# A change to a kernel

A Trainium2 kernel in Tile for eight cores. Each change is traced through the code before it is run; then its result is given, and at the end why.

## The inputs

From the reference program:

~~~python
D_MODEL = 1024
BATCH = 1
SEQ = 1024
DEPTH = 1
BRANCH_WIDTH = D_MODEL // 2
N_BRANCH = 3
FOX_HEAD_DIM = 64
FOX_HEADS = BRANCH_WIDTH // FOX_HEAD_DIM
FOX_BLOCK = 128
FOX_FORGET_BIAS = 2.0
ML_HEADS = 4
ML_DV = BRANCH_WIDTH // ML_HEADS
ML_DQK = ML_DV // 2
ML_CONV = 4
ML_CHUNK = 128
HG_HEADS = 4
HG_DV = BRANCH_WIDTH // HG_HEADS
HG_DK = 128
HG_CHUNK = 64
N_EXPERTS = 64
N_GROUPS = 8
TOPK_GROUPS = 4
TOP_K = 8
D_FF_EXPERT = D_MODEL // 4
D_FF_SHARED = D_MODEL // 4
ROUTE_SCALE = 2.5
MOE_BLOCK = 256
EPS = 1e-6
IN_SPLITS = (
    FOX_HEADS * FOX_HEAD_DIM, FOX_HEADS * FOX_HEAD_DIM, FOX_HEADS * FOX_HEAD_DIM, FOX_HEADS,
    2 * ML_HEADS * ML_DQK, ML_HEADS * ML_DV, ML_HEADS, ML_HEADS, ML_HEADS * ML_DV,
    HG_HEADS * HG_DK, HG_HEADS * HG_DK, HG_HEADS * HG_DV, HG_HEADS * HG_DV,
    N_BRANCH * D_MODEL,
)
kernel_name = "hybrid_fox_mlstm_hgrn2_moe_adaln"
~~~

The reference program's inputs, by name, type and shape, before any split over the cores:

~~~text
x: bfloat16 [1, 1024, 1024]
c: bfloat16 [1, 1024]
ada_w: bfloat16 [1, 1024, 6144]
ada_b: bfloat16 [1, 6144]
norm1_g: bfloat16 [1, 1024]
norm2_g: bfloat16 [1, 1024]
w_in: bfloat16 [1, 1024, 8208]
fox_bf: bfloat16 [1, 8]
fox_q_g: bfloat16 [1, 64]
fox_k_g: bfloat16 [1, 64]
mlstm_conv: bfloat16 [1, 4, 512]
mlstm_bi: bfloat16 [1, 4]
mlstm_bf: bfloat16 [1, 4]
mlstm_norm_g: bfloat16 [1, 512]
hgrn_lower_bounds: bfloat16 [1, 512]
hgrn_norm_g: bfloat16 [1, 512]
w_branch: bfloat16 [1, 3, 512, 1024]
w_out: bfloat16 [1, 1024, 1024]
router_w: bfloat16 [1, 1024, 64]
router_bias: bfloat16 [1, 64]
exp_w1: bfloat16 [1, 64, 1024, 256]
exp_w3: bfloat16 [1, 64, 1024, 256]
exp_w2: bfloat16 [1, 64, 256, 1024]
sh_w1: bfloat16 [1, 1024, 256]
sh_w3: bfloat16 [1, 1024, 256]
sh_w2: bfloat16 [1, 256, 1024]
~~~

## The kernel

This version passes the check below. Parts that the changes do not touch are left out, as marked.

~~~python
import contextlib
import numpy as np
import ml_dtypes
import concourse.bass as bass
import concourse.tile as tile
from concourse import mybir
from concourse.kernels.custom_comms.mesh import (
    tile_mesh_allgather_device,
    tile_mesh_alltoall_device,
    tile_mesh_reducescatter_device,
)
F32 = mybir.dt.float32
BF = mybir.dt.bfloat16
F16 = mybir.dt.float16
I32 = mybir.dt.int32
U32 = mybir.dt.uint32
U16 = mybir.dt.uint16
AF = mybir.ActivationFunctionType
OP = mybir.AluOpType
AX = mybir.AxisListType
RG = [list(range(8))]
EPS = 1e-6
NEG = -1e30
O_FQ, O_FK, O_FV, O_FF = 0, 512, 1024, 1536
O_MQ, O_MK, O_MV, O_MI, O_MF, O_MO = 1544, 1800, 2056, 2568, 2572, 2576
O_HF, O_HQ, O_HI, O_HG, O_G = 3088, 3600, 4112, 4624, 5136
NB = 15
NB_MIN = 13
LEVELS = (64, 32, 16, 8, 4, 2, 1)
def input_shard_spec():
    return {}
def _consts():
    s = np.arange(128)
    S, T = s[:, None], s[None, :]
    bf = ml_dtypes.bfloat16
    eye = np.eye(128, dtype=np.float32)
    masks = np.zeros((128, 6, 32), dtype=np.uint16)
    p, q = s[:, None] % 32, np.arange(32)[None, :]
    for i, h in enumerate(LEVELS[2:]):
        masks[:, i, :] = (p // (2 * h) == q // (2 * h)) & ((p // h) % 2 == 0) & ((q // h) % 2 == 1)
    masks[:, 5, :] = p == q
    B = np.zeros((128, 9, 128), dtype=np.float32)
# ... lines 43 to 54 left out
    return {
        "eyef": eye, "eyeb": eye.astype(bf), "masks": masks, "bmat": B.astype(np.float16),
        "negT": neg, "neg": np.ascontiguousarray(neg.T), "tri": (S <= T).astype(np.float32),
        "iota": np.tile(np.repeat(s.astype(np.float16), 16), (128, 1)), "tris": (S < T).astype(bf),
        "moec": np.concatenate([
            np.arange(8)[None, :] * 128 + S + 1.0, np.tile(128 * (7.0 - np.arange(8)), (128, 1)), np.tile(128 * np.arange(8) + 1.0, (128, 1)),
            1025.0 + S, np.tile(np.arange(64) + 0.0, (128, 1))], axis=1).astype(np.float32),
        "oh24": np.concatenate([onehot] * 3, axis=0).astype(bf), "bd": bd,
    }
def kernel(tc, ins, outs):
# ... lines 65 to 67 left out
    C = {k: nc.inline_tensor(v, name="cst_" + k) for k, v in _consts().items()}
    V, A, T, G, S = nc.vector, nc.scalar, nc.tensor, nc.gpsimd, nc.sync
    def dma(o, i):
        S.dma_start(out=o, in_=i)
    def kp(ap):
        return ap.rearrange("(k p) c -> p k c", p=128)
    x = ins["x"][0]
    w_in = kp(ins["w_in"][0])
    es = contextlib.ExitStack()
    with es:
# ... lines 78 to 80 left out
        drp = es.enter_context(tc.tile_pool(name="drp", bufs=1, space=bass.MemoryType.DRAM))
        h2d = drp.tile([1024, 1024], BF, name="h2d")
        yd = drp.tile([1152, 1024], BF, name="yd")
        md = drp.tile([3, 8, 128], F32, name="md")
        def psA(shape, dt=F32, name="pA"):
            return psp.tile(shape, dt, name=name, tag="A", bufs=2)
        def psP(shape, dt=F32, name="pP"):
            return psp.tile(shape, dt, name=name, tag="P", bufs=2)
        def psS(shape, dt=F32, name="pS"):
            return psp.tile(shape, dt, name=name, tag="S", bufs=2)
        def ct(name, shape, dt):
            t = cst.tile(shape, dt, name="c_" + name)
            dma(t[:], C[name][:])
            return t
        hp = contextlib.ExitStack()
        head = hp.enter_context(tc.sbuf_pool(name="head", bufs=1))
        wk = hp.enter_context(tc.sbuf_pool(name="wk", bufs=2))
        xo = head.tile([128, 1024], BF, name="xo")
        dma(xo[:], x[bass.ds(pid * 128, 128), :])
        cond_b = cst.tile([128, 8], BF, name="cond_b")
# ... lines 101 to 103 left out
        adab_t = cst.tile([128, 6], BF, name="adab_t")
        adat = per.tile([128, 6, 8, 128], BF, name="adat", tag="AD")
# ... lines 106 to 109 left out
        n1 = cst.tile([128, 8], BF, name="n1")
        dma(n1[:], ins["norm1_g"][0].rearrange("(k p) -> p k", p=128))
        eps = cst.tile([128, 1], F32, name="eps")
        V.memset(eps[:], EPS)
        one = cst.tile([128, 1], F32, name="one")
        V.memset(one[:], 1.0)
        onesb = cst.tile([128, 128], BF, name="onesb")
        V.memset(onesb[:], 1.0)
        onesf = cst.tile([128, 128], F32, name="onesf")
        V.memset(onesf[:], 1.0)
        wv = per.tile([128, 8, 451], BF, name="wv", tag="SW")
        wqg = per.tile([128, 8192], BF, name="wqg", tag="WO")
        xs = head.tile([128, 514], F32, name="xs")
        WVC = (O_FV, O_MV, O_HI, O_MO, O_HG)
# ... lines 124 to 128 left out
        cs = cst.tile([128, 8], F32, name="cs")
        A.activation(cs[:], cond_b[:], AF.Exp, scale=-1.0)
        junk = wk.tile([128, 1024], BF, name="junk", bufs=1)
        ss = cst.tile([128, 1], F32, name="ss")
        A.activation(junk[:], xo[:], AF.Square, accum_out=ss[:])
        A.activation(ss[:], ss[:], AF.Ln, bias=eps[:], scale=1.0 / 1024)
        A.activation(ss[:], ss[:], AF.Exp, scale=-0.5)
        V.tensor_scalar(cs[:], cs[:], 1.0, None, OP.add)
        V.reciprocal(cs[:], cs[:])
        cond = cst.tile([128, 8], BF, name="cond")
        V.tensor_tensor(cond[:], cs[:], cond_b[:], OP.mult)
        xn = wk.tile([128, 1024], BF, name="xn", tag="t2", bufs=3)
        V.tensor_scalar(xn[:], xo[:], ss[:], None, OP.mult)
        pt = psA([128, 8, 128], BF)
        for k in range(8):
            T.transpose(pt[:, k, :], xn[:, k * 128:(k + 1) * 128], eyeb[:])
        V.tensor_copy(xs[:, 0:512].bitcast(BF), pt[:].rearrange("p a b -> p (a b)"))
        modown = cst.tile([128, 6], F32, name="modown")
        modB = cst.tile([128, 8, 4], F32, name="modB")
        def mods(js, dst):
            for i, j in enumerate(js):
                pm = psA([128, 1])
                for k in range(8):
                    T.matmul(pm[:], lhsT=adaw[j][:, k, :], rhs=cond[:, k:k + 1], start=(k == 0), stop=(k == 7))
                V.tensor_tensor(dst[:, i:i + 1], pm[:], adab_t[:, j:j + 1], OP.add)
        mods((0, 1), xs[:, 512:514])
        xTo = per.tile([128, 8, 128], BF, name="xTo", tag="xTo")
# ... lines 156 to 173 left out
        gb_b = cst.tile([128, 3], BF, name="gb_b")
# ... lines 175 to 177 left out
        fg_b = cst.tile([128, 1], BF, name="fg_b")
        dma(fg_b[0:64, :], ins["fox_q_g"].rearrange("a b -> b a"))
        dma(fg_b[64:128, :], ins["fox_k_g"].rearrange("a b -> b a"))
        cw_b = cst.tile([128, 4], BF, name="cw_b")
# ... lines 182 to 192 left out
        grow = cst.tile([128, 2, 64], BF, name="grow")
# ... lines 194 to 199 left out
        n2 = cst.tile([128, 8], BF, name="n2")
        dma(n2[:], ins["norm2_g"][0].rearrange("(k p) -> p k", p=128))
        rw_b = head.tile([128, 8, 64], BF, name="rw_b")
        dma(rw_b[:], kp(ins["router_w"][0]))
        rbias = per.tile([128, 64], BF, name="rbias")
# ... lines 205 to 207 left out
        wbr = per.tile([128, 12, 1024], BF, name="wbr", tag="big")
        for b in range(3):
            dma(wbr[:, b * 4:(b + 1) * 4, :], kp(ins["w_branch"][0, b]))
        zero = wk.tile([128, 1024], BF, name="zero", tag="t2", bufs=3)
        G.memset(zero[:], 0.0)
        dma(yd[:].rearrange("(a p) f -> p a f", p=128), zero[:].unsqueeze(1).to_broadcast([128, 9, 1024]))
        xg8 = head.tile([128, 8, 514], F32, name="xg8", tag="xE")
        tile_mesh_allgather_device(tc, xg8[:], xs[:], "R p f -> S p R f", replica_groups=RG)
        modA = xg8[:, :, 512:514]
        xnT = xg8[:, :, 0:512].bitcast(BF).rearrange("p r (k t) -> p r k t", k=8)
        a1 = cst.tile([128, 8], F32, name="a1")
        V.scalar_tensor_tensor(a1[:], modA[:, :, 1], 1.0, n1[:], OP.add, OP.mult)
        b1 = cst.tile([128, 8], F32, name="b1")
        V.tensor_copy(b1[:], modA[:, :, 0])
        hT = head.tile([128, 8, 1024], BF, name="hT", tag="hTX")
        for k in range(8):
# ... lines 224 to 226 left out
            else:
                V.tensor_scalar(hk, xnT[:, :, k, :], a1[:, k:k + 1], b1[:, k:k + 1], OP.mult, OP.add)
        def proj(w, c0, m, evac):
            for hf in range(2):
                p = psP([m, 512])
                for k in range(8):
                    T.matmul(p[:], lhsT=w[:, k, c0:c0 + m], rhs=hT[:, k, hf * 512:(hf + 1) * 512], start=(k == 0), stop=(k == 7))
                evac(slice(hf * 512, (hf + 1) * 512), p)
        vt = head.tile([128, 8, 3, 65], BF, name="vt")
        G.memset(vt[:, :, :, 64:65], 1.0)
        tk = head.tile([128, 8, 259], F32, name="tk", tag="tk")
# ... lines 238 to 248 left out
        kaug = head.tile([68, 1024], BF, name="kaug")
        qaug = head.tile([68, 1024], BF, name="qaug")
        G.memset(qaug[64:68, :], 1.0)
        G.memset(qaug[64:65, :], 0.0)
        zc = head.tile([128, 3, 8], F32, name="zc")
        V.tensor_tensor(zc[:], tk[:, :, 256:259].rearrange("p t c -> p c t"), gb_b[:].unsqueeze(2).to_broadcast([128, 3, 8]), OP.add)
        def logsig(dst, src, e):
            A.activation(e, src, AF.Abs)
            A.activation(e, e, AF.Exp, scale=-1.0)
            A.activation(e, e, AF.Ln, bias=one[:])
            V.scalar_tensor_tensor(dst, src, 0.0, e, OP.min, OP.subtract)
        lfc = head.tile([128, 3, 8], F32, name="lfc")
        ec = head.tile([128, 3, 8], F32, name="ec")
        logsig(lfc[:], zc[:], ec[:])
        lfh = head.tile([128, 8, 128], F32, name="lfh")
        eh = head.tile([128, 8, 128], F32, name="eh", tag="f4")
        logsig(lfh[:], tk[:, :, 128:256], eh[:])
        lhi = head.tile([128, 8, 128], F16, name="lhi")
        V.tensor_copy(lhi[:], lfh[:])
        qf = head.tile([128, 1024], BF, name="qf")
        proj(wq, 0, 128, lambda sl, p: V.tensor_copy(qf[:, sl], p[:]))
        fg = cst.tile([128, 1], F32, name="fg")
        V.tensor_scalar(fg[0:64, :], fg_b[0:64, :], 0.125, None, OP.mult)
        V.tensor_copy(fg[64:128, :], fg_b[64:128, :])
        fsq = wk.tile([128, 1024], BF, name="junk", bufs=1)
        V.tensor_tensor(fsq[:], qf[:], qf[:], OP.mult)
        frs = head.tile([128, 1024], F32, name="frs", tag="f4")
# ... lines 276 to 281 left out
        ktmp = wk.tile([128, 1024], BF, name="ktmp", tag="t2", bufs=3)
# ... lines 283 to 285 left out
        E = head.tile([128, 9, 1024], BF, name="E", tag="xE")
# ... lines 287 to 297 left out
        lpre = head.tile([128, 3, 8], F32, name="lpre")
        zer8 = cst.tile([128, 8], F32, name="zer8")
# ... lines 300 to 306 left out
        cum = head.tile([128, 3, 8], F32, name="cum")
        V.tensor_copy(cum[:], pc[:])
        p3 = head.tile([128, 8, 4], BF, name="p3")
        V.memset(p3[:], 1.0)
        r0 = head.tile([128, 8], F32, name="r0")
        V.tensor_scalar(r0[:], cum[:, 0, :], -1.0, None, OP.mult)
        for j in range(3):
            V.tensor_copy(p3[:, :, j + 1], r0[:])
# ... lines 315 to 320 left out
        g = head.tile([128, 8], F32, name="g")
# ... lines 322 to 324 left out
        gTr = head.tile([8, 128], F32, name="gTr")
        V.tensor_copy(gTr[:], pg[:])
        rT = head.tile([8, 128], F32, name="rT")
# ... lines 328 to 330 left out
        rmx = head.tile([1, 8], F32, name="rmx")
        V.tensor_copy(rmx[:], pmx[:])
        mrow = head.tile([1, 9], F32, name="mrow")
# ... lines 334 to 337 left out
        mcb = head.tile([128, 9], F32, name="mcb")
# ... lines 339 to 341 left out
        m8c = head.tile([8, 1], F32, name="m8c")
        V.tensor_copy(m8c[:], pm8[:])
        nMT = head.tile([8, 128], F32, name="nMT")
# ... lines 345 to 347 left out
        nMc = head.tile([128, 8], F32, name="nMc")
        V.tensor_copy(nMc[:], pM[:])
        gn3 = head.tile([128, 2, 3, 8], BF, name="gn3")
        gnr = head.tile([128, 2, 8], F32, name="gnr")
# ... lines 352 to 360 left out
        gn = head.tile([24, 2, 128], BF, name="gn")
        V.tensor_copy(gn[:], pgn[:])
        ex = head.tile([128, 4, 8], F32, name="ex")
# ... lines 364 to 368 left out
        kt = head.tile([128, 8, 128], BF, name="kt")
        kd = head.tile([128, 8, 128], F32, name="kd", tag="f4")
        V.tensor_tensor(kd[:], lfh[:], tk[:, :, 128:256], OP.subtract)
        A.activation(kt[:], kd[:], AF.Exp)
        kh = head.tile([128, 1024], BF, name="kh")
# ... lines 374 to 377 left out
        mpad = head.tile([128, 1032], BF, name="mpad")
        G.memset(mpad[:, 0:8], 0.0)
        proj(wq, 128, 128, lambda sl, p: V.tensor_copy(mpad[:, 8 + sl.start:8 + sl.stop], p[:]))
        qh = head.tile([128, 1024], BF, name="qh")
        proj(wh, 0, 128, lambda sl, p: V.tensor_copy(qh[:, sl], p[:]))
        cwd = head.tile([128, 4, 128], BF, name="cwd")
        cw = cst.tile([128, 4], F32, name="cw")
        G.tensor_copy(cw[:], cw_b[:])
        for j in range(4):
            G.tensor_scalar(cwd[:, j, :], eyeb[:], cw[:, j:j + 1], None, OP.mult)
        mqk = head.tile([128, 1024], BF, name="mqk")
        for hf in range(2):
# ... lines 390 to 395 left out
        sg = wk.tile([128, 1024], BF, name="sg", tag="t2", bufs=3)
        A.activation(sg[:], qh[:], AF.Sigmoid)
        V.tensor_tensor(qh[:], qh[:], sg[:], OP.mult)
        csg = wk.tile([128, 1024], BF, name="csg", tag="t2", bufs=3)
        A.activation(csg[:], mqk[:], AF.Sigmoid)
        V.tensor_tensor(mqk[:], mqk[:], csg[:], OP.mult)
        mk = head.tile([64, 1024], BF, name="mk")
        dma(mk[:], mqk[64:128, :])
        osg = head.tile([128, 8, 2, 64], F32, name="osg")
        A.activation(osg[:].rearrange("p a b c -> p a (b c)"), tk[:, :, 0:128], AF.Sigmoid)
        G.tensor_tensor(osg[:, :, 1, :], osg[:, :, 1, :], tk[:, :, 64:128], OP.mult)
        G.tensor_tensor(osg[:], osg[:], grow[:].unsqueeze(1).to_broadcast([128, 8, 2, 64]), OP.mult)
        mods(range(2, 6), modown[:, 2:6])
        tile_mesh_allgather_device(tc, modB[:], modown[:, 2:6], "R p f -> S p R f", replica_groups=RG)
        ks = E[:, 8, :]
        V.tensor_tensor(ks, kh[:], ks, OP.mult)
        decl = head.tile([128, 8, 1], F32, name="decl")
# ... lines 413 to 418 left out
        st = head.tile([128, 64], F32, name="st")
        V.memset(st[:], 0.0)
        stbs = [None]
        kw = head.tile([128, 8, 64], BF, name="kw")
        pkm = psA([128, 8, 64], BF)
        for t in range(8):
            T.transpose(pkm[:, t, :], mqk[64:128, t * 128:(t + 1) * 128], eyeb[64:128, 64:128])
        V.scalar_tensor_tensor(kw[:], pkm[:], 0.125, win.unsqueeze(2).to_broadcast([128, 8, 64]), OP.mult, OP.mult)
        ms = head.tile([64, 65], F32, name="ms")
        V.memset(ms[:], 0.0)
        msb = [None]
        nmx = head.tile([128, 8], F32, name="nmx")
        nmb = head.tile([128, 8], BF, name="nmb")
        for i in range(8):
            ps = psS([128, 1024])
            n = (i + 1) * 128
            for c0 in range(0, n, 512):
                c1 = min(n, c0 + 512)
                last = c1 == n
                T.matmul(ps[:, c0:c1], lhsT=qaug[:, i * 128:(i + 1) * 128], rhs=kaug[:, c0:c1], start=True, stop=not last)
                if last:
                    T.matmul(ps[:, n - 128:n], lhsT=eyeb[:], rhs=neg[:], start=False, stop=True)
            V.tensor_reduce(nmx[:, i:i + 1], ps[:, 0:n], axis=AX.X, op=OP.max, negate=True)
        for t in range(7):
            pu = psA([128, 64])
            T.matmul(pu[:], lhsT=kst[:, t, :], rhs=vt[:, t, 2, 0:64], start=True, stop=True)
            V.scalar_tensor_tensor(st[:], st[:], decl[:, t, :], pu[:], OP.mult, OP.add)
            sb = head.tile([128, 64], BF, name="stb%d" % t)
            G.tensor_copy(sb[:], st[:])
            stbs.append(sb)
        gsnd = head.tile([128, 8, 3, 128], BF, name="gsnd", tag="gs")
        for i in range(3):
            def ev_g(sl, p, i=i):
                A.activation(gsnd[:, sl.start // 128:sl.stop // 128, i, :], p[:].rearrange("p (s t) -> p s t", t=128), AF.Sigmoid)
            proj(wgt, i * 128, 128, ev_g)
        gT = per.tile([128, 24, 128], BF, name="gT", tag="gT")
# ... lines 455 to 460 left out
        for t in range(7):
# ... lines 462 to 464 left out
            sb = head.tile([64, 65], BF, name="msb%d" % t)
            G.tensor_copy(sb[:], ms[:])
            msb.append(sb)
        X = [E[:, i, :] for i in range(7)]
        khv, qhv = kh[:], qh[:]
        for i, h in enumerate(LEVELS):
            xv, ev, kv, qv = (a.rearrange("p (n two h) -> p n two h", two=2, h=h) for a in (X[i], E[:, i, :], khv, qhv))
            X_ = G if i < 2 else V
# ... lines 473 to 476 left out
        at = head.tile([128, 8, 128], BF, name="at")
        G.memset(at[:], 0.0)
        a32 = head.tile([128, 8, 32], BF, name="a32")
        G.memset(a32[:], 0.0)
        a2 = cst.tile([128, 8], F32, name="a2")
        V.scalar_tensor_tensor(a2[:], modB[:, :, 2], 1.0, n2[:], OP.add, OP.mult)
        col3 = cst.tile([128, 3, 8], F32, name="col3")
# ... lines 484 to 486 left out
        rT3 = cst.tile([8, 3, 128], F32, name="rT3")
# ... lines 488 to 491 left out
        rw = per.tile([128, 8, 64], F32, name="rw", tag="tmp", bufs=2)
        G.tensor_copy(rw[:], rw_b[:])
        rwa = per.tile([128, 8, 64], F32, name="rwa")
        G.tensor_tensor(rwa[:], rw[:], a2[:].unsqueeze(2).to_broadcast([128, 8, 64]), OP.mult)
        A.preload_act_table_set("natural_log_exp_and_others")
        yall = head.tile([128, 8, 196], BF, name="yall")
        yf, ym2, yh2 = yall[:, :, 0:64], yall[:, :, 64:130], yall[:, :, 130:196]
        yin = per.tile([128, 8, 196], BF, name="yin")
        gs2 = head.tile([128, 3, 1024], BF, name="gs2", tag="hTX")
        wm = gs2[:, 0].rearrange("p (a b) -> p a b", a=8)
        pe = psS([128, 8, 128])
        for q4 in range(2):
            t4 = slice(q4 * 4, q4 * 4 + 4)
            T.matmul(pe[:, t4, :], lhsT=gn[:, 0, :], rhs=oh24[:, t4, :], start=True, stop=False)
            for t in range(q4 * 4, q4 * 4 + 4):
                T.matmul(pe[:, t, :], lhsT=oh24[:, t, :], rhs=gn[:, 1, :], start=False, stop=False)
            T.matmul(pe[:, t4, :], lhsT=eyeb[:], rhs=negT[:].unsqueeze(1).to_broadcast([128, 4, 128]), start=False, stop=True)
        A.activation(wm, pe[:], AF.Exp)
        wout = per.tile([128, 8, 1024], BF, name="wout", tag="WO")
# ... lines 511 to 514 left out
        rows3 = per.tile([128, 3, 1024], F32, name="rows3", tag="AD")
# ... lines 516 to 522 left out
        pfa = per.tile([128, 4608], BF, name="pfa", tag="SW")
# ... lines 524 to 536 left out
        ym = head.tile([128, 8, 65], F32, name="ym")
        for hf in range(2):
# ... lines 539 to 546 left out
            if hf == 0:
                V.tensor_copy(ym[:, 0, :], pin[:, 0, :])
                V.tensor_tensor(ym[:, 1:4, :], pit[:, 1:4, :], einter[:, 1:4].unsqueeze(2).to_broadcast([128, 3, 65]), OP.mult)
                V.tensor_tensor(ym[:, 1:4, :], ym[:, 1:4, :], pin[:, 1:4, :], OP.add)
            else:
                V.tensor_tensor(ym[:, hs_, :], pit[:], einter[:, hs_].unsqueeze(2).to_broadcast([128, 4, 65]), OP.mult)
                V.tensor_tensor(ym[:, hs_, :], ym[:, hs_, :], pin[:], OP.add)
        dn = head.tile([128, 8, 1], F32, name="dn")
# ... lines 555 to 559 left out
        sqm = wk.tile([128, 8, 64], F32, name="sqm", bufs=1)
        V.tensor_tensor(sqm[:], yv_, yv_, OP.mult)
        V.tensor_reduce(ym2[:, :, 64:66].bitcast(F32), sqm[:], axis=AX.X, op=OP.add)
        V.tensor_tensor(ym2[:, :, 0:64], yv_, osg[:, :, 0, :], OP.mult)
        for li in range(6):
# ... lines 565 to 591 left out
        sqh = wk.tile([128, 8, 64], F32, name="sqm", bufs=1)
        V.tensor_tensor(sqh[:], yh, yh, OP.mult)
        V.tensor_reduce(yh2[:, :, 64:66].bitcast(F32), sqh[:], axis=AX.X, op=OP.add)
        V.tensor_tensor(yh2[:, :, 0:64], yh, osg[:, :, 1, :], OP.mult)
        for hf in range(2):
# ... lines 597 to 601 left out
            rc = wk.tile([128, 4, 1], F32, name="rc")
            V.reciprocal(rc[:], po[:, :, 64:65])
            V.tensor_tensor(yf[:, hf * 4:hf * 4 + 4, :], po[:, :, 0:64], rc[:].to_broadcast([128, 4, 64]), OP.mult)
        tile_mesh_alltoall_device(tc, yin[:].bitcast(F32), yall[:].bitcast(F32), replica_groups=RG)
        actm.__exit__(None, None, None)
        hp.close()
        E_ = mybir.EngineType
        mm_ = tc.manual_schedule(engines={E_.PE, E_.Pool, E_.DVE, E_.Activation})
        mm_.__enter__()
        moe = es.enter_context(tc.sbuf_pool(name="moe", bufs=1, reuse_waits="tile"))
        mw = es.enter_context(tc.sbuf_pool(name="mw", bufs=2, reuse_waits="tile"))
        w13 = moe.tile([128, 8, 8, 512], BF, name="w13")
        w2s = moe.tile([128, 8, 2, 1024], BF, name="w2s")
        def load_part(g, m):
            if m < 2:
                dma(w13[:, g, :, m * 256:(m + 1) * 256], ins[("exp_w1", "exp_w3")[m]][0].rearrange("e (k p) c -> p e k c", p=128)[:, bass.ds(pid + 8 * g, 1)].rearrange("p e k c -> p (e k) c"))
            else:
                dma(w2s[:, g], ins["exp_w2"][0].rearrange("e (k p) c -> p e k c", p=128)[:, bass.ds(pid + 8 * g, 1)].rearrange("p e k c -> p (e k) c"))
        def load_expert(g):
            for m in range(3):
                load_part(g, m)
# ... lines 623 to 629 left out
        crow = per.tile([128, 64], F32, name="crow")
        A.copy(crow[:], pcr[:])
        ma = per.tile([128, 6144], BF, name="ma", tag="SW")
# ... lines 633 to 636 left out
        ssq = cst.tile([128, 2, 4, 1], F32, name="ssq")
# ... lines 638 to 642 left out
        V.tensor_copy(yr[:, 0].rearrange("p h (two d) -> p h two d", two=2), yin[:, :, 0:64].rearrange("p (h two) d -> p h two d", two=2))
        def yt(b):
            pt = psA([128, 4, 128], BF)
            for i in range(4):
                T.transpose(pt[:, i, :], yr[:, b, i, :], eyeb[:])
            (A.copy if b else V.tensor_copy)(yT[:, b * 4:b * 4 + 4, :], pt[:])
        def ybr(b, hf):
            p = psP([128, 4, 128])
            for i in range(4):
                r = hf * 4 + i
                for k in range(4):
                    T.matmul(p[:, i, :], lhsT=wbr[:, b * 4 + k, r * 128:(r + 1) * 128], rhs=yT[:, b * 4 + k, :], start=(k == 0), stop=(k == 3))
            return p
        def gate(b, hf, p, dst):
            V.tensor_tensor(dst, p[:], gT[:, b * 8 + hf * 4:b * 8 + hf * 4 + 4, :], OP.mult)
        hsl = [slice(0, 4), slice(4, 8)]
        yt(0)
        for b in (1, 2):
            V.tensor_tensor(yr[:, b].rearrange("p h (two d) -> p h two d", two=2), yv2[:, b - 1, :, :, 0:64], ssq[:, b - 1].unsqueeze(3).to_broadcast([128, 4, 2, 64]), OP.mult)
        p = ybr(0, 0)
        yt(1)
# ... lines 664 to 667 left out
        for b in (1, 2):
            for hf in range(2):
                p = ybr(b, hf)
                tmp = per.tile([128, 4, 128], F32, name="tmp", tag="tmp", bufs=2)
# ... lines 672 to 674 left out
        big2 = per.tile([128, 12288], BF, name="big2", tag="big")
        B = big2[:, 0:4096].bitcast(F16).rearrange("p (h c j) -> p h c j", h=2, j=16)
        iota = big2[:, 10240:12288].bitcast(F16).rearrange("p (c j) -> p c j", j=16)
        sw13 = big2[:, 4096:8192].rearrange("p (k c) -> p k c", k=8)
        sw2 = big2[:, 8192:10240].rearrange("p (k c) -> p k c", k=2)
        dma(sw13[:, :, 0:256], kp(ins["sh_w1"][0]))
        dma(sw13[:, :, 256:512], kp(ins["sh_w3"][0]))
        dma(sw2, kp(ins["sh_w2"][0]))
        dma(iota, C["iota"][:].rearrange("p (c j) -> p c j", j=16))
        x1T = ma[:, 0:2048].bitcast(F32).rearrange("p (a b) -> p a b", a=8)
        pw = [psP([128, 4, 128]) for _ in range(2)]
        for hf in range(2):
            for r in range(8):
                p = pw[r // 4]
                for k in range(hf * 4, hf * 4 + 4):
                    T.matmul(p[:, r % 4, :], lhsT=wout[:, k, r * 128:(r + 1) * 128], rhs=mgb[:, k, :], start=(k == 0 and r % 4 == 0), stop=(k == 7 and r % 4 == 3))
        for r in range(8):
            V.scalar_tensor_tensor(x1T[:, r, :], pw[r // 4][:, r % 4, :], modB[:, r, 0:1], xTo[:, r, :], OP.mult, OP.add)
        xsq = ma[:, 2048:3072].rearrange("p (a b) -> p a b", a=8)
        for hf in range(2):
            A.activation(xsq[:, hsl[hf], :], x1T[:, hsl[hf], :], AF.Square)
        pl = psA([128, 64])
        for k in range(8):
            T.matmul(pl[:], lhsT=x1T[:, k, :], rhs=rwa[:, k, :], start=(k == 0), stop=(k == 7))
        pr = psA([128, 1])
        for k in range(8):
            T.matmul(pr[:], lhsT=xsq[:, k, :], rhs=onesb[:, 0:1], start=(k == 0), stop=(k == 7))
        rs2 = moe.tile([128, 1], F32, name="rs2")
        A.activation(rs2[:], pr[:], AF.Ln, bias=eps[:], scale=1.0 / 1024)
        A.activation(rs2[:], rs2[:], AF.Exp, scale=-0.5)
        sc = moe.tile([128, 64], F32, name="sc")
        V.scalar_tensor_tensor(sc[:], pl[:], rs2[:], crow[:], OP.mult, OP.add)
        A.activation(sc[:], sc[:], AF.Exp, scale=-1.0)
        V.tensor_scalar(sc[:], sc[:], 1.0, None, OP.add)
        V.reciprocal(sc[:], sc[:])
        px = psS([128, 8, 128])
        for k in range(8):
            T.transpose(px[:, k, :], x1T[:, k, :], eyef[:])
        pxf = px[:].rearrange("p a b -> p (a b)")
        h2f = ma[:, 3072:5120].bitcast(F32)
        h2t = per.tile([128, 1024], BF, name="h2t", tag="xTo")
        base = moe.tile([128, 1024], F32, name="base")
        ch = moe.tile([128, 8, 8], F32, name="ch")
        V.tensor_tensor(ch[:].rearrange("p a b -> p (a b)"), sc[:], rbias[:], OP.add)
        m8 = moe.tile([128, 8, 8], F32, name="m8")
        for g in range(8):
            V.max(m8[:, g, :], ch[:, g, :])
        gs = moe.tile([128, 8], F32, name="gs")
        V.tensor_tensor(gs[:], m8[:, :, 0], m8[:, :, 1], OP.add)
        g8 = moe.tile([128, 8], F32, name="g8")
        V.max(g8[:], gs[:])
        pen = moe.tile([128, 8, 1], F32, name="pen")
        V.tensor_scalar(pen[:, :, 0], gs[:], g8[:, 3:4], -1e30, OP.is_lt, OP.mult)
        V.tensor_tensor(ch[:], ch[:], pen[:].to_broadcast([128, 8, 8]), OP.add)
        t8 = moe.tile([128, 8], F32, name="t8")
        chf = ch[:].rearrange("p a b -> p (a b)")
        V.max(t8[:], chf)
        wsel = moe.tile([128, 64], F32, name="wsel")
        V.scalar_tensor_tensor(wsel[:], chf, t8[:, 7:8], sc[:], OP.is_ge, OP.mult)
        ws = moe.tile([128, 1], F32, name="ws")
        V.tensor_reduce(ws[:], wsel[:], axis=AX.X, op=OP.add)
        V.reciprocal(ws[:], ws[:])
        wn = moe.tile([128, 8, 8], F16, name="wn")
        V.tensor_scalar(wn[:].rearrange("p c g -> p g c"), wsel[:].rearrange("p (g c) -> p g c", c=8), ws[:], 2.5, OP.mult, OP.mult)
        W = moe.tile([128, 8, 8], F16, name="W")
        tile_mesh_alltoall_device(tc, W[:], wn[:], replica_groups=RG)
        rs2b = moe.tile([128, 1], F32, name="rs2b")
        V.scalar_tensor_tensor(rs2b[:], ws[:], 0.0, rs2[:], OP.mult, OP.add)
        for hf in range(2):
            sl = slice(hf * 512, (hf + 1) * 512)
            V.scalar_tensor_tensor(h2f[:, sl], pxf[:, sl], rs2b[:], a2row[:, sl], OP.mult, OP.mult)
            (V if hf else G).tensor_tensor(h2t[:, sl], h2f[:, sl], sh2row[:, sl], OP.add)
        A.copy(base[:], pxf)
        tile_mesh_allgather_device(tc, h2d[:], h2t[:], "R p f -> S (R p) f", replica_groups=RG)
        w13f = w13[:].rearrange("p e k c -> p (e k c)")
        w2f = w2s[:].rearrange("p e i c -> p (e i c)")
        def st_x(xg):
            pt = psP([128, 8, 128], BF)
            for k in range(8):
                T.transpose(pt[:, k, :], xg[:, k * 128:(k + 1) * 128], eyeb[:])
            xT = mw.tile([128, 8, 128], BF, name="xT", bufs=2)
            A.copy(xT[:], pt[:])
            return xT
        def st_1a(xT, wa):
            ph = psA([128, 512])
            for k in range(8):
                T.matmul(ph[:], lhsT=xT[:, k, :], rhs=wa(k), start=(k == 0), stop=(k == 7))
            return ph
        def st_1b(ph, w):
            s1 = mw.tile([128, 256], F32, name="s1")
            A.activation(s1[:], ph[:, 0:256], AF.Silu)
            hid = mw.tile([128, 256], BF, name="hid")
            V.scalar_tensor_tensor(hid[:], s1[:], w, ph[:, 256:512], OP.mult, OP.mult)
            return hid
        def st_2a(hid):
            pt = psP([128, 2, 128], BF)
            for i in range(2):
                T.transpose(pt[:, i, :], hid[:, i * 128:(i + 1) * 128], eyeb[:])
            hidT = mw.tile([128, 2, 128], BF, name="hidT")
            V.tensor_copy(hidT[:], pt[:])
            return hidT
        def st_2b(hidT, wb):
            po = psS([128, 1024])
            for hf in range(2):
                for i in range(2):
                    T.matmul(po[:, hf * 512:(hf + 1) * 512], lhsT=hidT[:, i, :], rhs=wb(i, hf), start=(i == 0), stop=(i == 1))
            return po
        tok1, dco, e1, pad, bio = moec[:, 0:8], moec[:, 8:16], moec[:, 16:24], moec[:, 24:25], moec[:, 25:89]
        B8 = [128, 8, 8]
        M = moe.tile([128, 9, 8], BF, name="M")
        V.memset(M[:, 8, :], 0.0)
        Ms = M[:, 0:8, :]
        V.tensor_scalar(Ms, W[:], 0.0, None, OP.is_gt)
        def load_after(g, src, parts=range(3)):
            for m in parts:
                G.tensor_copy(w13[0:1, g, 0, m * 256:m * 256 + 1] if m < 2 else w2s[0:1, g, 0, 0:1], src)
                load_part(g, m)
        load_after(3, W[0:1, 0, 0:1])
        pr = psA([128, 9, 8])
        T.matmul(pr[:].rearrange("p a b -> p (a b)"), lhsT=tris[:], rhs=M[:].rearrange("p a b -> p (a b)"), start=True, stop=False)
        for r in range(8):
            T.matmul(pr[:, r + 1:9, :], lhsT=onesb[:], rhs=M[:, r:r + 1, :].to_broadcast([128, 8 - r, 8]), start=False, stop=(r == 7))
        sxT = st_x(h2t)
        sph = st_1a(sxT, lambda k: sw13[:, k, :])
        ri = moe.tile([128, 8], I32, name="ri")
        V.tensor_scalar(ri[:], pr[:, 8, :], 127.0, None, OP.add)
        V.tensor_scalar(ri[:], ri[:], 7, None, OP.arith_shift_right)
        nx = moe.tile([128, 8], F32, name="nx")
        V.tensor_scalar(nx[:], ri[:], 1.0, 0.0, OP.subtract, OP.max)
        xe = moe.tile([128, 9], F32, name="xe")
        V.memset(xe[:], 0.0)
        zr = moe.tile([128, 8], F32, name="zr")
        V.memset(zr[:], 0.0)
        V.tensor_tensor_scan(xe[:, 1:9], nx[:], zr[:], 0.0, OP.add, OP.add)
        dd = moe.tile([128, 8], F32, name="dd")
        V.scalar_tensor_tensor(dd[:], xe[:, 0:8], 128.0, dco, OP.mult, OP.add)
        ku = moe.tile(B8, F32, name="ku")
        V.tensor_tensor(ku[:], pr[:, 0:8, :], e1.unsqueeze(1).to_broadcast(B8), OP.add)
        key = moe.tile(B8, F32, name="key")
        V.scalar_tensor_tensor(key[:], pr[:, 0:8, :], 128.0, dd[:].unsqueeze(1).to_broadcast(B8), OP.is_ge, OP.mult)
        V.tensor_tensor(key[:], key[:], ku[:], OP.add)
        V.tensor_tensor(key[:], key[:], Ms, OP.mult)
        k8 = moe.tile(B8, F32, name="k8")
        for r in range(8):
            V.max(k8[:, r, :], key[:, r, :])
        k4 = k8[:, :, 0:4]
        B4 = [128, 8, 4]
        ki = moe.tile(B4, I32, name="ki")
        V.tensor_scalar(ki[:], k4, 1.0, None, OP.subtract)
        li_ = moe.tile(B4, I32, name="li_")
        V.tensor_scalar(li_[:], ki[:], 127, None, OP.bitwise_and)
        lo = moe.tile(B4, F16, name="lo")
        V.tensor_copy(lo[:], li_[:])
        V.tensor_scalar(ki[:], ki[:], 7, None, OP.arith_shift_right)
        bt = moe.tile(B4, F32, name="bt")
        V.tensor_copy(bt[:], ki[:])
        lof = lo[:].rearrange("p a b -> p (a b)")
        for h in range(2):
            V.tensor_tensor(B[:, h], iota, lof[:, h * 16:(h + 1) * 16].unsqueeze(1).to_broadcast([128, 128, 16]), OP.is_equal)
        ix = per.tile([128, 3072], BF, name="ix", tag="gT")
        w5 = ix[:, 0:512].bitcast(F32).rearrange("p (a b c) -> p a b c", a=8, b=4)
        V.tensor_tensor(w5, key[:].unsqueeze(2).to_broadcast([128, 8, 4, 8]), k4.unsqueeze(3).to_broadcast([128, 8, 4, 8]), OP.is_equal)
        G.tensor_tensor(w5, w5, W[:].unsqueeze(2).to_broadcast([128, 8, 4, 8]), OP.mult)
        W4 = moe.tile([128, 8, 4, 1], F32, name="W4")
        V.tensor_reduce(W4[:], w5, axis=AX.X, op=OP.add)
        be = moe.tile([1, 40], F32, name="be")
        bc = moe.tile([1, 40, 8], F32, name="bc")
        def slots(b0, n, nm):
            H = ix[:, 512:512 + 32 * n].bitcast(F16).rearrange("p (a n) -> p a n", n=n)
            V.tensor_tensor(H, bt[:].rearrange("p a b -> p (a b)").unsqueeze(2).to_broadcast([128, 32, n]), bio[:, b0:b0 + n].unsqueeze(1).to_broadcast([128, 32, n]), OP.is_equal)
            HV = ix[:, 512 + 32 * n:512 + 96 * n].bitcast(F16).rearrange("p (a b n) -> p a b n", b=2, n=n)
            V.tensor_tensor(HV[:, :, 0, :].rearrange("p (a b) n -> p a b n", a=8), H.rearrange("p (a b) n -> p a b n", a=8), tok1.unsqueeze(2).unsqueeze(3).to_broadcast([128, 8, 4, n]), OP.mult)
            V.tensor_tensor(HV[:, :, 1, :], H, W4[:].rearrange("p a b c -> p (a b) c").to_broadcast([128, 32, n]), OP.mult)
            pi = psA([128, 2, n])
            for j in range(32):
                T.matmul(pi[:].rearrange("p a b -> p (a b)"), lhsT=B[:, j // 16, :, j % 16], rhs=HV[:, j].rearrange("p a b -> p (a b)"), start=(j == 0), stop=(j == 31))
            ig = moe.tile([128, n], U32, name="ig" + nm, bufs=1)
            V.tensor_scalar(ig[:], pi[:, 0, :], 1.0, 0.0, OP.subtract, OP.max)
            sv = moe.tile([128, 2, n], F32, name="sv" + nm, bufs=1)
            V.tensor_copy(sv[:], pi[:])
            iz = moe.tile([128, n], F32, name="iz" + nm, bufs=1)
            V.tensor_scalar(iz[:], sv[:, 0, :], 0.0, pad, OP.is_equal, OP.mult)
            isc = moe.tile([128, n], U32, name="isc" + nm, bufs=1)
            V.scalar_tensor_tensor(isc[:], sv[:, 0, :], -1.0, iz[:], OP.add, OP.add)
            return ig, isc, sv
        ig, isc, sv = slots(0, NB, "")
        V.tensor_tensor(bc[:], xe[0:1, 1:9].unsqueeze(1).to_broadcast([1, 40, 8]), bio[0:1, 0:40].unsqueeze(2).to_broadcast([1, 40, 8]), OP.is_le)
        hs = st_1b(sph, one[:])
        V.tensor_reduce(be[:], bc[:], axis=AX.X, op=OP.add)
        bei = moe.tile([1, 40], I32, name="bei")
        V.tensor_scalar(bei[:], be[:], 7.0, None, OP.min)
        po = st_2b(st_2a(hs), lambda i, hf: sw2[:, i, hf * 512:(hf + 1) * 512])
        shr = ma[:, 0:2048].bitcast(F32)
        A.copy(shr, po[:])
        ev = [b if b < 8 else nc.values_load(bei[0:1, b - 8:b - 7], engines=[mybir.EngineType.PE], min_val=0, max_val=7) for b in range(NB)]
        wo2 = per.tile([128, 8192], BF, name="wo2", tag="WO")
        xgs = [wo2[:, i * 1024:1024 + i * 1024] for i in range(4)]
        obs = [wo2[:, 4096 + i * 1024:5120 + i * 1024] for i in range(4)]
        nbi = moe.tile([1, 1], I32, name="nbi")
        V.tensor_scalar(nbi[:], xe[0:1, 8:9], 8.0, None, OP.add)
        nblk = nc.values_load(nbi[0:1, 0:1], min_val=8, max_val=40)
        def more_blocks():
            with tc.If(nblk > NB):
                with tc.For_i(0, nblk - NB, 1) as it:
                    cur = mw.tile([128, 8], F32, name="cur", bufs=1)
                    V.tensor_copy(cur[:, 0:1], bio[:, bass.ds(it + NB, 1)])
                    ebt = mw.tile([1, 1], I32, name="ebt", bufs=1)
                    V.tensor_copy(ebt[:], bei[0:1, bass.ds(it + (NB - 8), 1)])
                    H = ix[:, 2200:2232].bitcast(F16)
                    HV = ix[:, 2240:2304].bitcast(F16).rearrange("p (a b) -> p a b", b=2)
                    V.tensor_scalar(H, bt[:].rearrange("p a b -> p (a b)"), cur[:, 0:1], None, OP.is_equal)
                    V.tensor_tensor(HV[:, :, 0].rearrange("p (a b) -> p a b", a=8), H.rearrange("p (a b) -> p a b", a=8), tok1.unsqueeze(2).to_broadcast([128, 8, 4]), OP.mult)
                    V.tensor_tensor(HV[:, :, 1], H, W4[:].rearrange("p a b c -> p (a b c)"), OP.mult)
                    pi = psA([128, 2])
                    for j in range(32):
                        T.matmul(pi[:], lhsT=B[:, j // 16, :, j % 16], rhs=HV[:, j, :], start=(j == 0), stop=(j == 31))
                    V.tensor_copy(cur[:, 1:3], pi[:])
                    V.tensor_scalar(cur[:, 3:4], cur[:, 1:2], 0.0, pad, OP.is_equal, OP.mult)
                    gi = mw.tile([128, 2], U32, name="gi", bufs=1)
                    V.tensor_scalar(gi[:, 0:1], cur[:, 1:2], 1.0, 0.0, OP.subtract, OP.max)
                    V.scalar_tensor_tensor(gi[:, 1:2], cur[:, 1:2], -1.0, cur[:, 3:4], OP.add, OP.add)
                    ee = nc.values_load(ebt[0:1, 0:1], engines=[E_.SP], min_val=0, max_val=7)
                    sl_ = bass.ds(pid + 8 * ee, 1)
                    for m, nm in enumerate(("exp_w1", "exp_w3")):
                        dma(w13[:, 7, :, m * 256:(m + 1) * 256], ins[nm][0].rearrange("e (k p) c -> p e k c", p=128)[:, sl_].rearrange("p e k c -> p (e k) c"))
                    dma(w2s[:, 7], ins["exp_w2"][0].rearrange("e (k p) c -> p e k c", p=128)[:, sl_].rearrange("p e k c -> p (e k) c"))
                    G.indirect_dma_start(obs[2], None, h2d[:], bass.IndirectOffsetOnAxis(gi[:, 0:1], 0))
                    hT_ = st_2a(st_1b(st_1a(st_x(obs[2]), lambda k: w13[:, 7, k, :]), cur[:, 2:3]))
                    po = st_2b(hT_, lambda ii, hf: w2s[:, 7, ii, hf * 512:(hf + 1) * 512])
                    V.tensor_tensor(obs[3], po[:], g2row, OP.mult)
                    G.indirect_dma_start(yd[:], bass.IndirectOffsetOnAxis(gi[:, 1:2], 0), obs[3], None, compute_op=OP.add)
        def gather(i):
            G.indirect_dma_start(xgs[i % 4], None, h2d[:], bass.IndirectOffsetOnAxis(ig[:, i:i + 1], 0))
        def blocks(nb):
            xTs, hids = {}, {}
            for b in range(-1, nb + 1):
                step(b, nb, xTs, hids)
        def step(b, nb, xTs, hids):
            if b + 3 < nb:
                gather(b + 3)
            if b in (-1, 0):
                load_after(b + 5, xgs[b + 1][0:1, 0:1])
            i = b - 1
            if 0 <= i < nb:
                hT_ = st_2a(hids.pop(i))
            if 0 <= b + 1 < nb:
                xTs[b + 1] = st_x(xgs[(b + 1) % 4])
            if 0 <= b < nb:
                hids[b] = st_1b(st_1a(xTs.pop(b), lambda k: w13f[:, bass.ds(ev[b] * 4096 + k * 512, 512)]), sv[:, 1, b:b + 1])
            if 0 <= i < nb:
                po = st_2b(hT_, lambda ii, hf: w2f[:, bass.ds(ev[i] * 2048 + (ii * 1024 + hf * 512), 512)])
                V.tensor_tensor(obs[i % 4], po[:], g2row, OP.mult)
                G.indirect_dma_start(yd[:], bass.IndirectOffsetOnAxis(isc[:, i:i + 1], 0), obs[i % 4], None, compute_op=OP.add)
            for g_, m in {1: ((6, 0), (6, 1)), 2: ((6, 2),), 3: ((7, 0), (7, 1)), 4: ((7, 2),)}.get(b, ()):
                load_after(g_, xgs[b % 4][0:1, 0:1], (m,))
            if b == 5:
                G.tensor_tensor(shr, shr, g2row, OP.mult)
            if b == 7:
                G.tensor_tensor(base[:], base[:], shr, OP.add)
        gather(0)
        gather(1)
        more_blocks()
        with contextlib.ExitStack() as arms:
            for nb in range(NB_MIN, NB):
                with tc.If(nblk <= nb) as cmp:
                    blocks(nb)
                arms.enter_context(cmp.Else())
            blocks(NB)
        mm_.__exit__(None, None, None)
        slab = per.tile([128, 2, 8, 512], BF, name="slab", tag="big")
        every = per.tile([128, 2, 8, 512], BF, name="every", tag="WO")
        fin = moe.tile([128, 2, 512], BF, name="fin")
        o3 = out[0].rearrange("(r p) d -> p r d", p=128)
        with tc.collective(replica_groups=RG, shared_outs=[slab[:], every[:]], sems=4) as cc:
            sm, inc = cc.sems, [0] * 4
            for hf in range(2):
                inc[hf] = cc.remote_dma_broadcast_einops(slab[:, hf], yd[0:1024, hf * 512:(hf + 1) * 512], remote_sem=sm[hf], rearrange="R (S p) f -> S p R f")
            for hf in range(2):
                cc.wait_inc(sm[hf], inc[hf], acquire=[slab[:, hf]])
                p = psA([128, 512])
                for r in range(8):
                    T.matmul(p[:], lhsT=eyeb[:], rhs=slab[:, hf, r, :], start=(r == 0), stop=(r == 7))
                V.tensor_tensor(fin[:, hf], p[:], base[:, hf * 512:(hf + 1) * 512], OP.add)
                inc[2 + hf] = cc.remote_dma_broadcast_einops(every[:, hf], fin[:, hf], remote_sem=sm[2 + hf], repeat="R p f -> S p R f")
            for hf in range(2):
                cc.wait_inc(sm[2 + hf], inc[2 + hf], acquire=[every[:, hf]])
                S.dma_start(out=o3[:, :, hf * 512:(hf + 1) * 512], in_=every[:, hf])
~~~

## The check

Each version is built for the chip and then run in the instruction-level simulator with its race detector on. The run must end, and the outputs must be finite and agree with the reference within bounds. A version can fail by a data race, a semaphore race, a deadlock, NaN or inf, wrong values, a read of memory that it has not written, or a refusal by the build. The simulator fills memory that was never written with NaN and refuses most reads of bytes that still belong to an earlier tile. Tile gives a tile its slot at its first write; tiles of one tag take their slots in the order in which the code first writes them, while other ready work may be reordered; a deadlock over slots is found when the kernel is built.

## Change 1, to the kernel above

~~~diff
--- before.py
+++ after.py
@@ -829,25 +829,33 @@
         bt = moe.tile(B4, F32, name="bt")
         V.tensor_copy(bt[:], ki[:])
         lof = lo[:].rearrange("p a b -> p (a b)")
-        for h in range(2):
-            V.tensor_tensor(B[:, h], iota, lof[:, h * 16:(h + 1) * 16].unsqueeze(1).to_broadcast([128, 128, 16]), OP.is_equal)
         ix = per.tile([128, 3072], BF, name="ix", tag="gT")
         w5 = ix[:, 0:512].bitcast(F32).rearrange("p (a b c) -> p a b c", a=8, b=4)
         V.tensor_tensor(w5, key[:].unsqueeze(2).to_broadcast([128, 8, 4, 8]), k4.unsqueeze(3).to_broadcast([128, 8, 4, 8]), OP.is_equal)
         G.tensor_tensor(w5, w5, W[:].unsqueeze(2).to_broadcast([128, 8, 4, 8]), OP.mult)
-        W4 = moe.tile([128, 8, 4, 1], F32, name="W4")
-        V.tensor_reduce(W4[:], w5, axis=AX.X, op=OP.add)
         be = moe.tile([1, 40], F32, name="be")
         bc = moe.tile([1, 40, 8], F32, name="bc")
+        bei = moe.tile([1, 40], I32, name="bei")
+        nbi = moe.tile([1, 1], I32, name="nbi")
+        def block_experts():
+            V.tensor_tensor(bc[:], xe[0:1, 1:9].unsqueeze(1).to_broadcast([1, 40, 8]), bio[0:1, 0:40].unsqueeze(2).to_broadcast([1, 40, 8]), OP.is_le)
+            V.tensor_reduce(be[:], bc[:], axis=AX.X, op=OP.add)
+            V.tensor_scalar(bei[:], be[:], 7.0, None, OP.min)
+            V.tensor_scalar(nbi[:], xe[0:1, 8:9], 8.0, None, OP.add)
         def slots(b0, n, nm):
             H = ix[:, 512:512 + 32 * n].bitcast(F16).rearrange("p (a n) -> p a n", n=n)
             V.tensor_tensor(H, bt[:].rearrange("p a b -> p (a b)").unsqueeze(2).to_broadcast([128, 32, n]), bio[:, b0:b0 + n].unsqueeze(1).to_broadcast([128, 32, n]), OP.is_equal)
+            W4 = moe.tile([128, 8, 4, 1], F32, name="W4")
+            V.tensor_reduce(W4[:], w5, axis=AX.X, op=OP.add)
             HV = ix[:, 512 + 32 * n:512 + 96 * n].bitcast(F16).rearrange("p (a b n) -> p a b n", b=2, n=n)
             V.tensor_tensor(HV[:, :, 0, :].rearrange("p (a b) n -> p a b n", a=8), H.rearrange("p (a b) n -> p a b n", a=8), tok1.unsqueeze(2).unsqueeze(3).to_broadcast([128, 8, 4, n]), OP.mult)
             V.tensor_tensor(HV[:, :, 1, :], H, W4[:].rearrange("p a b c -> p (a b) c").to_broadcast([128, 32, n]), OP.mult)
             pi = psA([128, 2, n])
-            for j in range(32):
-                T.matmul(pi[:].rearrange("p a b -> p (a b)"), lhsT=B[:, j // 16, :, j % 16], rhs=HV[:, j].rearrange("p a b -> p (a b)"), start=(j == 0), stop=(j == 31))
+            for h in range(2):
+                V.tensor_tensor(B[:, h], iota, lof[:, h * 16:(h + 1) * 16].unsqueeze(1).to_broadcast([128, 128, 16]), OP.is_equal)
+                for j in range(h * 16, h * 16 + 16):
+                    T.matmul(pi[:].rearrange("p a b -> p (a b)"), lhsT=B[:, j // 16, :, j % 16], rhs=HV[:, j].rearrange("p a b -> p (a b)"), start=(j == 0), stop=(j == 31))
+            block_experts()
             ig = moe.tile([128, n], U32, name="ig" + nm, bufs=1)
             V.tensor_scalar(ig[:], pi[:, 0, :], 1.0, 0.0, OP.subtract, OP.max)
             sv = moe.tile([128, 2, n], F32, name="sv" + nm, bufs=1)
@@ -856,13 +864,9 @@
             V.tensor_scalar(iz[:], sv[:, 0, :], 0.0, pad, OP.is_equal, OP.mult)
             isc = moe.tile([128, n], U32, name="isc" + nm, bufs=1)
             V.scalar_tensor_tensor(isc[:], sv[:, 0, :], -1.0, iz[:], OP.add, OP.add)
-            return ig, isc, sv
-        ig, isc, sv = slots(0, NB, "")
-        V.tensor_tensor(bc[:], xe[0:1, 1:9].unsqueeze(1).to_broadcast([1, 40, 8]), bio[0:1, 0:40].unsqueeze(2).to_broadcast([1, 40, 8]), OP.is_le)
+            return ig, isc, sv, W4
+        ig, isc, sv, W4 = slots(0, NB, "")
         hs = st_1b(sph, one[:])
-        V.tensor_reduce(be[:], bc[:], axis=AX.X, op=OP.add)
-        bei = moe.tile([1, 40], I32, name="bei")
-        V.tensor_scalar(bei[:], be[:], 7.0, None, OP.min)
         po = st_2b(st_2a(hs), lambda i, hf: sw2[:, i, hf * 512:(hf + 1) * 512])
         shr = ma[:, 0:2048].bitcast(F32)
         A.copy(shr, po[:])
@@ -870,9 +874,6 @@
         wo2 = per.tile([128, 8192], BF, name="wo2", tag="WO")
         xgs = [wo2[:, i * 1024:1024 + i * 1024] for i in range(4)]
         obs = [wo2[:, 4096 + i * 1024:5120 + i * 1024] for i in range(4)]
-        nbi = moe.tile([1, 1], I32, name="nbi")
-        V.tensor_scalar(nbi[:], xe[0:1, 8:9], 8.0, None, OP.add)
-        nblk = nc.values_load(nbi[0:1, 0:1], min_val=8, max_val=40)
         def more_blocks():
             with tc.If(nblk > NB):
                 with tc.For_i(0, nblk - NB, 1) as it:
@@ -933,6 +934,7 @@
                 G.tensor_tensor(base[:], base[:], shr, OP.add)
         gather(0)
         gather(1)
+        nblk = nc.values_load(nbi[0:1, 0:1], min_val=8, max_val=40)
         more_blocks()
         with contextlib.ExitStack() as arms:
             for nb in range(NB_MIN, NB):
~~~

### Trace

1. The hunks, in order.
 - Hunk 1a: the two `B[:, h]` compares leave their place before `ix`. `W4` and its reduce leave the outer scope. `bei` and `nbi` are now created beside `be` and `bc`, and `block_experts()` holds four VectorE instructions writing `bc`, `be`, `bei`, `nbi`.
 - Hunk 1b, in `slots`: `W4` is created and reduced after `H`. The compares are split by `h`, each before 16 of the 32 matmuls into `pi` (tag "A"). `block_experts()` follows.
 - Hunk 2: `slots` also returns `W4`, and the old `bc`, `be`, `bei` lines go.
 - Hunk 3: the old `nbi` tile, its write and the `nblk` load go.
 - Hunk 4: `nblk = nc.values_load(...)` comes after `gather(1)` and before `more_blocks()`.

2. Matmul indices. For h=0, `range(h * 16, h * 16 + 16)` gives j=0..15 and `j // 16` is 0. For h=1 it gives j=16..31 and `j // 16` is 1. First trip: j=0, start=True, stop=False, reading `B[:, 0, :, 0]` and `HV[:, 0]`. Middle trip: j=16, both flags false, reading `B[:, 1, :, 0]`. Last trip: j=31, stop=True, reading `B[:, 1, :, 15]`. All 32 terms are summed once and in the old order, so `pi` holds the same sum.

3. Could the gap between the halves spoil the accumulation? The Trainium skill's PSUM page says that a later `first_mm` in the same bank and quadrant clears the bits, and that VectorE writes do not change them. The only instruction issued between j=15 and j=16 is the VectorE write of `B[:, 1]`, which is in SBUF. PE is in the `manual_schedule` set, so no other matmul enters between them, and live tiles hold separate banks. The group stays whole.

4. Does the write of `B[:, 1]` touch what PE reads for the first half? `B` is `big2[:, 0:4096]` seen as fp16 with h=2, c=128, j=16. Half 0 covers elements 0..2047, bytes 0..4095 per partition, and half 1 covers bytes 4096..8191. `B[:, 0, :, 15]` ends at element 127*16+15 = 2047. The byte ranges are disjoint. `iota` starts at element 10240, and `sw13` and `sw2` fill 4096..10239, so the outputs miss those too. Matmul 0 depends on the write of half 0 and matmul 16 on that of half 1, both traced before their readers, so Tile puts the waits there.

5. Inputs of the moved compares: `lof` is a view of `lo`, written by `V.tensor_copy(lo[:], li_[:])` earlier. Nothing rewrites `lo` or `li_` in between; `ki` is shifted in place, but `lo` was taken before that. Both inputs are SBUF tensors starting at partition 0, so the quadrant hazard of two SBUF inputs does not arise.

6. The `ix` regions with n=15: `w5` is elements 0..511. `H` is 512..991 (32*15 = 480). `HV` is 992..1951 (512+1440 = 1952). The tile has 3072. Now `H` is written while GpSimd may still be multiplying `w5` by `W`. Is that a race? The ranges 0..511 and 512..991 do not meet. The shared port can only delay one engine. `V.tensor_reduce(W4[:], w5, ...)` is traced after the GpSimd multiply and gets a wait on it, so it does not see the unmultiplied compare result.

7. `W4` readers. `HV[:, :, 1, :]` reads the local `W4` two instructions after the reduce. `more_blocks` reads `W4` through the outer scope, whose name is bound by `ig, isc, sv, W4 = slots(0, NB, "")`. The assignment inside `slots` makes that name local to `slots`, and the returned object is the same tile. `more_blocks()` is called later. `slots` is called once, so the bufs=1 tag is allocated once. No name is unbound.

8. `block_experts` reads `xe` (memset, then the scan writes 1:9), `bio` (a view of `moec`), and the tiles `bc` and `be`, and it writes `bc`, `be`, `bei`, `nbi`. Its order is compare to `bc`, reduce to `be`, min to `bei`, and `nbi` from `xe[0:1, 8:9]`. Each instruction reads what an earlier one wrote. The skill's VectorE page warns that program order alone does not make a same-engine read-after-write safe. All four accesses are ordinary tile accesses outside any critical section, so Tile supplies the needed semaphore, including bc to be and be to bei. Operands, dtypes and shapes equal those of the removed lines.

9. Who consumes `bei` and `nbi`? The `ev` list loads `bei[0:1, 0:1]` up to `bei[0:1, 6:7]` on PE for b=8..14, after `slots` returns. Inside `more_blocks`, `bei[0:1, bass.ds(it + 7, 1)]` is also later. `nbi` is written in `slots` and loaded after the gathers. Nothing rewrites either tile. The value remains xe[8]+8, within the declared 8..40 as before.

10. Is `nblk` used before it is bound? The uses are `tc.If(nblk > NB)` and `nblk - NB` inside `more_blocks`, and `tc.If(nblk <= nb)` in the arms. The bind comes straight before `more_blocks()`. `gather` uses only `xgs`, `h2d` and `ig`. `load_part` uses `pid`. All uses follow the bind.

11. Could moving the load past the gathers form a wait cycle? On GpSimd the order is now gather(0), gather(1), then the register load. Gather(0) waits for `ig`, for the gathered `h2d`, and for the old "WO" tile `wout`, whose readers were the `pw` matmuls. None of these needs `nblk`. The register load waits for the VectorE write of `nbi`, which precedes `ig` on VectorE and has no gather behind it. The graph has no way back.

12. PSUM slots of tag "A", two of them, around the change: `pr` [128, 9, 8], `sph`, then `pi`. `pi` takes the slot of `pr`, whose readers are `ri`, `ku` and `key`. All three precede `slots` on VectorE. `sph` is read by `hs` after `slots`, and needs no slot from `pi`. VectorE must pass `ig` and `sv`, which wait on matmul 31. That waits on the write of `B[:, 1]`, which comes earlier on VectorE than `ig`. PE waits only on earlier VectorE work, so there is no deadlock. The `block_experts` instructions between them wait on no PE work.

13. Tail of `slots`: `ig`, `sv`, `iz`, `isc` are unchanged and read `pi` after j=31. `hs = st_1b(sph, one[:])` follows, with the `ph` operands as before. `A.copy(shr, po[:])` overwrites `ma[:, 0:2048]`, the bytes of `x1T`, and its place relative to `x1T` readers has not moved.

14. Space: `bei`, `nbi` and `W4` keep their sizes and pool, only their creation moves. No tile is added. The lines left out of `_consts` hold mask and constant values that no changed index depends on.

15. Weighing: the moves keep every writer before its readers. The riskiest new access is VectorE writing `B[:, 1]` while PE reads `B[:, 0]`. The ranges 0..4095 and 4096..8191 bytes close it, with the traced dependency guarding matmul 16. Next is the late `nblk` load, closed by the `nbi` write inside `block_experts()` and by the bind before `more_blocks()`. The forecast is a pass with the same values, with VectorE compares overlapping the first 16 matmuls.

Verdict before the run: it passes the check (chance of passing: 95 in 100).

### Result

The version passed the check.

## Why change 1 passed

A near version read memory that it had not written, or went out of bounds:

~~~text
concourse.bass_interp.WorkerFailure: Worker process crashed during simulation: 1 (exit code 1), 2 (exit code 1), 3 (exit code 1), 4 (exit code 1), 5 (exit code 1), 6 (exit code 1), 7 (exit code 1), 8 (exit code 1)
Worker 1 raised RuntimeError: Attempt to read data for sbuf tensor bc_1851 (id: 178) accessed memory that's potentially conflicting with
- junk_492 (line 273, id: 62)
- ym_1089 (line 537, id: 131)
- dn_1114 (line 554, id: 132)
~~~

From that version to this one:

~~~diff
--- before.py
+++ after.py
@@ -839,4 +839,5 @@
         nbi = moe.tile([1, 1], I32, name="nbi")
         def block_experts():
+            V.tensor_tensor(bc[:], xe[0:1, 1:9].unsqueeze(1).to_broadcast([1, 40, 8]), bio[0:1, 0:40].unsqueeze(2).to_broadcast([1, 40, 8]), OP.is_le)
             V.tensor_reduce(be[:], bc[:], axis=AX.X, op=OP.add)
             V.tensor_scalar(bei[:], be[:], 7.0, None, OP.min)
@@ -866,5 +867,4 @@
             return ig, isc, sv, W4
         ig, isc, sv, W4 = slots(0, NB, "")
-        V.tensor_tensor(bc[:], xe[0:1, 1:9].unsqueeze(1).to_broadcast([1, 40, 8]), bio[0:1, 0:40].unsqueeze(2).to_broadcast([1, 40, 8]), OP.is_le)
         hs = st_1b(sph, one[:])
         po = st_2b(st_2a(hs), lambda i, hf: sw2[:, i, hf * 512:(hf + 1) * 512])
~~~

The easiest place to break was `block_experts()`, which is called inside `slots`. The definition reads `bc` in `V.tensor_reduce(be[:], bc[:], axis=AX.X, op=OP.add)`, so the compare that fills `bc` must be traced before that call. The passing version has it as the function's first line, `V.tensor_tensor(bc[:], ..., OP.is_le)`. The kernel before the change also kept the order: the compare, then `hs`, then the reduce.

The near version left the compare after `ig, isc, sv, W4 = slots(0, NB, "")`. The reduce then ran before any write to `bc`. The message names exactly that tile, "Attempt to read data for sbuf tensor bc_1851", on bytes that had belonged to `junk`, `ym` and `dn`, tiles whose space `moe` reuses. The message does not name the reading instruction, but this reduce is the only instruction that reads `bc`. The deciding rule, that most reads of bytes still belonging to an earlier tile are refused, comes from the check's description and the message.

The other moved names hold too. `nbi` is written in `block_experts()` before `nblk` is loaded, `W4` is reduced before `HV[:, :, 1, :]` and is returned for `more_blocks`, and each `B[:, h]` is written before the 16 matmuls that read it. What the near version would return on a chip is not run.

The trace in hindsight. The forecast was right. Step 8 decided it: it lists the compare to `bc` first and each later instruction reading what an earlier one wrote, which is the order the near version lacked. Steps 7, 9 and 10 close the other moved names. Recounting gives the same figures: `H` 512..991, `HV` 992..1951, halves of `B` at bytes 0..4095 and 4096..8191, `bei` columns 0 to 6. Step 13 is wrong in one detail: only `ig` and `sv` read `pi`, while `iz` reads `sv` and `isc` reads `sv` and `iz`; nothing in the forecast turned on it. Step 3 leaned on a guess about the builder, that the `manual_schedule` set keeps other matmuls out between j=15 and j=16; the printed code shows only the issue order. The result settles in the build and the simulator the doubts over slots of tag "A", the split accumulation and the later `nblk` load.

To carry over. When instructions are gathered into a helper called at an earlier point, check that the write of every tile the helper reads moved with it, or is traced before the call.
